# A change to a kernel

A Trainium2 kernel in raw Bass. Each change is traced through the code before it is run; then its result is given, and at the end why.

## The inputs

From the reference program:

~~~python
D_MODEL = 1024
BATCH = 1
SEQ = 512
DEPTH = 2
N_META = 16
HG_HEADS = 8
HG_KDIM = 128
HG_VDIM = 128
HG_WIDTH = HG_HEADS * HG_VDIM
HG_QK_WIDTH = HG_HEADS * HG_KDIM
CHUNK = 16
AT_HEADS = 8
AT_HEAD_DIM = 64
AT_WIDTH = AT_HEADS * 2 * AT_HEAD_DIM
MIX_WIDTH = HG_WIDTH + AT_WIDTH
Q_BLOCK = 128
ROPE_THETA = 10000.0
NORM_EPS = 1e-6
F_FLOOR = 1e-30
IN_COLS = (HG_QK_WIDTH, HG_QK_WIDTH, HG_QK_WIDTH, HG_WIDTH, HG_WIDTH,
           AT_WIDTH, AT_WIDTH, AT_WIDTH, AT_WIDTH)
IN_WIDTH = 9216
kernel_name = "hymba_hgrn2_diffattn_encoder"
_drawn_inputs = setup_inputs
def setup_inputs(seed: int = 0) -> dict:
    key = jax.random.key(seed)
    ks = jax.random.split(key, 10)
    f32 = jnp.float32
    return {
        "x": jax.random.normal(ks[0], (BATCH, SEQ, D_MODEL), f32),
        "meta_tokens": jax.random.normal(ks[1], (N_META, D_MODEL), f32),
        "norm_g": 1.0 + 0.02 * jax.random.normal(ks[2], (DEPTH, D_MODEL), f32),
        "w_in": jax.random.normal(ks[3], (DEPTH, D_MODEL, IN_WIDTH), f32) * D_MODEL ** -0.5,
        "hg_lb_logits": jax.random.normal(ks[4], (DEPTH, 2, HG_QK_WIDTH), f32),
        "hg_norm_g": 1.0 + 0.02 * jax.random.normal(ks[5], (DEPTH, HG_VDIM), f32),
        "diff_lambda": 0.1 * jax.random.normal(ks[6], (DEPTH, 4, AT_HEAD_DIM), f32),
        "diff_subln_g": 1.0 + 0.02 * jax.random.normal(ks[7], (DEPTH, 2 * AT_HEAD_DIM), f32),
        "w_out": jax.random.normal(ks[8], (DEPTH, MIX_WIDTH, D_MODEL), f32) * MIX_WIDTH ** -0.5,
        "final_norm_g": 1.0 + 0.02 * jax.random.normal(ks[9], (D_MODEL,), f32),
    }
def setup_inputs(seed=0):
    import zlib
    import numpy as np
    out = dict(_drawn_inputs(seed))
    spreads = {}
    factors = {'hg_norm_g': 4.737, 'diff_subln_g': 6.23, 'final_norm_g': 2.855}
    for name, (base, spread) in spreads.items():
        noise = np.random.default_rng([zlib.crc32(name.encode()), seed]).standard_normal(out[name].shape)
        drawn = base * np.exp(spread * noise) if base else spread * noise
        out[name] = jnp.asarray(drawn.astype(out[name].dtype))
    for name, factor in factors.items():
        out[name] = (out[name] * factor).astype(out[name].dtype)
    return out
~~~

## The kernel

This version passes the check below. Parts that the changes do not touch are left out, as marked.

~~~python
import math
from contextlib import ExitStack
import concourse.bass as bass
import numpy as np
from concourse import mybir
P = 128
DEPTH = 2
D_MODEL = 1024
N_META = 16
SEQ = 512
T = N_META + SEQ
HALF = T // 2
HG_HEADS = 8
AT_HEADS = 8
AT_HEAD_DIM = 64
HEADS = HG_HEADS + AT_HEADS
KT = D_MODEL // P
IN_TILES = 9216 // P
OUT_TILES = D_MODEL // P
NORM_EPS = 1e-6
F_FLOOR = 1e-30
ROPE_THETA = 10000.0
N_CHUNKS = SEQ // P
LEVELS = 8
META_LEVELS = 5
HG_TILES = ("zf", "zb", "q", "v", "g")
AT_TILES = ("aq", "ak", "av", "ag")
STAGE_USE = {"zf": 0, "zb": 1, "g": 2, "aq": 0, "ak": 1, "ag": 2}
TOTALS_AT = {}
# ... lines 30 to 33 left out
TOTALS = _at
EARLY_TILES = 4
EARLY_K = KT - 1
def layer_units():
    units = []
    for c in range(HEADS):
        units += [(what, c, i, c - 1) for i, what in enumerate(HG_TILES if c < HG_HEADS else AT_TILES)]
        if c == HG_HEADS + 1:
            units += [("outA", c, j, c - 1) for j in range(OUT_TILES)]
    units += [("outB", HEADS, j, HEADS - 1) for j in range(EARLY_TILES)]
    units += [("outB", HEADS, j, HEADS) for j in range(EARLY_TILES, EARLY_TILES + 2)]
    units += [("outC", HEADS, 0, HEADS)]
    return units + [("outB", HEADS, j, HEADS) for j in range(EARLY_TILES + 2, OUT_TILES)]
UNITS = layer_units()
LAYER_UNITS = len(UNITS)
FIRST_UNIT = {c: next(i for i, u in enumerate(UNITS) if u[1] == c and u[0] != "outA") for c in range(HEADS)}
OUT_A_END = max(i for i, u in enumerate(UNITS) if u[0] == "outA") + 1
OUT_B = UNITS.index(("outB", HEADS, 0, HEADS - 1))
OUT_LATE = OUT_B + EARLY_TILES
OUT_C = OUT_LATE + 2
TILE_ORDER = (EARLY_TILES, EARLY_TILES + 1, *range(EARLY_TILES), *range(EARLY_TILES + 2, OUT_TILES))
TURN_KEYS = LEVELS + 1
HG_STEPS = LEVELS + 5
AT_STEPS = 2 * 6 + 1
DECAY_STEP = TURN_KEYS + 1
HG_FEED = (2, 3, 3, 3, 3, 3, 4, 4, 3, 3, 3, 4, 2)
AT_FEED = (3, 3, 3, 2, 2, 3, 2, 3, 2, 3, 2, 2, 2)
LAST_FEED = (2, 2, 1, 1, 3, 3, 3, 3, 2, 3, 2, 2, 1)
STACK_AFTER = {FIRST_UNIT[c] + (12 if c == HG_HEADS + 1 else 6): c - HG_HEADS for c in range(HG_HEADS, HEADS)}
def steps_of(c):
    return HG_STEPS if c < HG_HEADS else AT_STEPS
def mix_step(c):
    return HG_STEPS - 2 if c < HG_HEADS else 3
def stack_step(c):
    return HG_STEPS - 2 if c < HG_HEADS else 2 * 5 - 1
def share_fed(c, s):
    shares = HG_FEED if c < HG_HEADS else AT_FEED if c < HEADS - 1 else LAST_FEED
    return sum(shares[:s + 1]) / sum(shares)
def fed_units(c):
    fed = [i for i, u in enumerate(UNITS) if u[3] == c]
    return fed[0], fed[-1] + 1
def pieces_per_unit(c):
    return EARLY_K if c == HEADS - 1 else KT
def pieces_by(c, s):
    if s < 0:
        return 0
    first, last = fed_units(c)
    pieces = (last - first) * pieces_per_unit(c)
    return round(share_fed(c, s) * pieces)
def units_after(c, s):
    first, _ = fed_units(c)
    n = pieces_per_unit(c)
    return range(first + pieces_by(c, s - 2) // n, first + pieces_by(c, s - 1) // n)
def unit_of(tile):
    return next(i for i, u in enumerate(UNITS) if u[0] == "outB" and u[2] == tile)
def units_left(c):
    return units_after(c, steps_of(c)) if c >= 0 else ()
# ... lines 91 to 103 left out
def units_not_followed(c):
    end = steps_of(c)
    late = [i for t in (end - 2, end - 1) for i in units_after(c, t)] if HG_HEADS < c < HEADS - 1 else []
    return [*late, *units_left(c)]
def encoder_trunk(nc, x_t, w_units, norm_g, lb_logits, hg_gain, lambdas, at_gain, final_g,
# ... lines 109 to 112 left out
    ALU = mybir.AluOpType
    ACT = mybir.ActivationFunctionType
    X = mybir.AxisListType.X
    N_RAW = 2
    N_CUT = 3
    ctx = ExitStack()
    with ctx:
        def sb(name, shape, dt=f32):
            return ctx.enter_context(nc.sbuf_tensor(name, shape, dt))
        def sem(name):
            return ctx.enter_context(nc.semaphore(name))
# ... lines 124 to 130 left out
        w_lo = sb("w_lo", [P, N_CUT, KT, P], f32r)
        masks = sb("masks", [P, LEVELS - 1, P], i32)
        ident = sb("ident", [P, P])
        ones = sb("ones", [P, P])
        cos_sin = sb("cos_sin", [P, 2, T])
# ... lines 136 to 144 left out
        stage = sb("stage", [P, 2, 2, T])
        gate_f = sb("gate_f", [P, 3, T])
        totals = sb("totals", [P, 3, TOTALS])
        decay = sb("decay", [P, 4, T])
        qkk = sb("qkk", [P, 2, 3, T])
        qk_dec = sb("qk_dec", [P, 2, 2, T])
        q_stack = sb("q_stack", [P, 2, T], f32r)
        k_stack = sb("k_stack", [P, 2, T], f32r)
        k_low = sb("k_low", [P, T], f32r)
        gates = sb("gates", [P, 2, T])
        v_t = sb("v_t", [P, T])
        v_main = sb("v_main", [P, N_CHUNKS, P])
        v_meta = sb("v_meta", [N_META, P])
        cols = sb("cols", [P, 2 * N_CHUNKS, P])
        state_f = sb("state_f", [P, N_CHUNKS, P])
        state_b = sb("state_b", [P, N_CHUNKS, P])
        lam_in = state_f[:, :, :].rearrange("p a (b d) -> p a b d", b=2)
        lam_prod = state_b[:, 0:DEPTH, :].rearrange("p a (b d) -> p (a b) d", b=2)
        score = sb("score", [P, N_CHUNKS, P])
        score_meta = sb("score_meta", [N_META, N_META])
        o_rows = sb("o_rows", [P, N_CHUNKS + 1, P])
        o_sums = sb("o_sums", [P, N_CHUNKS + 1])
        o_inv = sb("o_inv", [P, N_CHUNKS + 1])
        minus_half = sb("minus_half", [P, N_CHUNKS + 1])
        mixed_t = sb("mixed_t", [P, T])
        sq = mixed_t
# ... lines 171 to 175 left out
        proj = [ctx.enter_context(nc.psum_tensor(f"proj{i}", [P, 2, 512], f32)) for i in range(2)]
        pair = ctx.enter_context(nc.psum_tensor("pair", [P, 2, 512], f32))
        main = ctx.enter_context(nc.psum_tensor("main", [P, 512], f32))
        meta = ctx.enter_context(nc.psum_tensor("meta", [P, 512], f32))
        consts_in = sem("consts_in")
        x_in = [sem(f"x_in{k}") for k in range(KT)]
        gain_in = sem("gain_in")
        raw_in = [sem(f"raw_in{i}") for i in range(N_RAW)]
        out_stored = sem("out_stored")
        ones_set = sem("ones_set")
        hi_cut = sem("hi_cut")
        lo_cut = sem("lo_cut")
        unit_done = sem("unit_done")
        evacuated = [sem(f"evacuated{i}") for i in range(2)]
        stage_read = sem("stage_read")
        decay_set = sem("decay_set")
        qk_ready = sem("qk_ready")
# ... lines 193 to 195 left out
        v_turned = sem("v_turned")
        v_ready = sem("v_ready")
        k_turned = sem("k_turned")
        k_ready = sem("k_ready")
# ... lines 200 to 239 left out
        comps = (slice(0, AT_HEAD_DIM), slice(AT_HEAD_DIM, P))
        both = slice(0, HALF)
        def chunk(c):
            return slice(N_META + c * P, N_META + (c + 1) * P)
        def evac_count(t):
            return t // 2 + 1
        def last_out(l, j):
            return pair if j % 2 == 0 else proj[(l * LAYER_UNITS + OUT_C) % 2]
        def squares(j):
            return slice((j % N_CHUNKS) * P, (j % N_CHUNKS + 1) * P)
        def two(ap):
            return ap.rearrange("p (h n) -> p h n", h=2)
        def block_half(x, m, half):
            first = 0 if m < N_META else N_META
            return x[:, :, first:T].rearrange("p a (b h m) -> p a b h m", h=2, m=m)[:, :, :, half, :]
        def block_totals(a, m, half):
            n = (T if m <= N_META else SEQ) // m
            skip = 1 if m == N_META else 0
            src = gate_f[:, a, 0:T] if m == 1 else \
                totals[:, a, TOTALS_AT[m] + skip:TOTALS_AT[m] + n]
            return src.rearrange("p a (b h) -> p a b h", h=2)[:, :, :, half]
        def u_out(k):
            if k < 4:
                return decay[:, k, N_META:T]
            return qkk[:, (k - 4) // 2, (k - 4) % 2, N_META:T]
        block = ctx.enter_context(nc.Block())
        @block.sync
        def _(sp):
            def stack_other(a):
                sp.wait_ge(stack_hi, 4 * (a + 1))
                for comp, rows in enumerate(comps):
                    sp.dma_start(k_stack[comps[1 - comp], comp, :].bitcast(f32),
                                 k_stack[rows, comp, :].bitcast(f32)).then_inc(stacked, 16)
                sp.wait_ge(stack_lo, 4 * a + 2)
                for comp, rows in enumerate(comps):
                    sp.dma_start(q_stack[comps[1 - comp], comp, :].bitcast(f32), gate_f[rows, 2, :])\
                        .then_inc(stacked, 16)
# ... lines 277 to 279 left out
            for u in range(DEPTH * LAYER_UNITS):
                if u == N_RAW:
                    for dst, src in ((ident[:, :], identity), (lb[:, :, :], lb_logits), (g_hg[:, :], hg_gain),
                                     (g_at[:, :], at_gain), (g_final[:, :], final_g),
                                     (masks[:, :, :], level_masks), (cos_sin[:, :, :], rope),
                                     (lam_in[:, :, :, :], lambdas)):
                        sp.dma_start(dst, src).then_inc(consts_in, 16)
# ... lines 287 to 295 left out
        @block.gpsimd
        def _(pool):
            pool.memset(ones[:, :], 1.0).then_inc(ones_set, 1)
            pool.memset(eps_count[:, :], D_MODEL * NORM_EPS).then_inc(ones_set, 1)
            pool.memset(o_sums[:, :], 0.0).then_inc(ones_set, 1)
            pool.memset(minus_half[:, :], -0.5).then_inc(ones_set, 1)
            def cut_low(u):
                pool.wait_ge(hi_cut, u + 1)
                pool.tensor_tensor(w_lo[:, u % N_CUT, :, :], w_raw[:, u % N_RAW, :, :],
                                   w_hi[:, u % N_CUT, :, :].bitcast(f32), ALU.subtract)\
                    .then_inc(lo_cut, 1)
            def set_decay(l, c):
                g = l * HG_HEADS + c
                if g > 0:
                    pool.wait_ge(qk_ready, 10 * g)
                if c == 0:
                    pool.wait_ge(h_sq_summed, l + 1)
                pool.memset(decay[:, 1, :], 1.0).then_inc(decay_set, 1)
                pool.memset(decay[:, 3, :], 1.0).then_inc(decay_set, 1)
            def invert_rms(n):
                pool.wait_ge(sq_ready, n + 1)
                if n > 0:
                    pool.wait_ge(o_scaled, n)
                pool.tensor_scalar(o_inv[:, :], o_sums[:, :], P * NORM_EPS, None, ALU.add)\
                    .then_inc(pool_step, 1)
                pool.wait_ge(pool_step, n + 1)
                pool.tensor_tensor(o_inv[:, :], o_inv[:, :], minus_half[:, :], ALU.pow)\
                    .then_inc(o_inv_ready, 1)
            def cut_mixed(n):
                pool.wait_ge(mix_hi_ready, n + 1)
                pool.tensor_tensor(mix_lo[:, n % 8, :], mixed_t[:, :],
                                   mix_hi[:, n % 8, :].bitcast(f32), ALU.subtract)\
                    .then_inc(mix_lo_ready, 1)
# ... lines 329 to 332 left out
                def follow(units):
                    for i in units:
                        if base + i + N_CUT < DEPTH * LAYER_UNITS:
                            cut_low(base + i + N_CUT)
# ... lines 337 to 351 left out
        def _(act):
            own = [0]
            first_squares = [0]
            def step(ins):
                own[0] += 1
                ins.then_inc(act_step, 1)
                return own[0]
            def cut_high(u):
                act.wait_ge(raw_in[u % N_RAW], 16 * (u // N_RAW + 1))
                if u >= N_CUT:
                    act.wait_ge(unit_done, u - N_CUT + 1)
                act.activation(w_hi[:, u % N_CUT, :, :], w_raw[:, u % N_RAW, :, :], ACT.Copy)\
                    .then_inc(hi_cut, 1)
            def square_h(n, k):
                tile = k
                if n == 0:
                    act.wait_ge(x_in[k], 16)
                else:
                    l, tile = n - 1, TILE_ORDER[k]
                    if tile < EARLY_TILES - 1:
                        act.wait_ge(last_added, l * (EARLY_TILES - 1) + tile + 1)
                    else:
                        t = l * LAYER_UNITS + (OUT_C if tile == EARLY_TILES - 1 else unit_of(tile))
                        act.wait_ge(evacuated[t % 2], evac_count(t))
                if k >= 4:
                    act.wait_ge(h_sq_added, n * (KT - 2) + max(k - 4, 1))
                act.activation(decay[:, k % 4, :], h[:, tile, :], ACT.Square).then_inc(h_sq, 1)
            def root(n):
                act.wait_ge(h_sq_summed, n + 1)
                act.activation(two(sq[:, :]), pair[:, :, both], ACT.Sqrt, bias=eps_count[:, :])\
                    .then_inc(root_ready, 1)
            def load_root_table():
                step(act.activation(warm[:, :], eps_count[:, :], ACT.Sqrt))
            def set_decay(l, c):
                g = l * HG_HEADS + c
                act.wait_ge(stage_read, 3 * (l * HEADS + c) + 2)
                if g > 0:
                    act.wait_ge(qk_ready, 10 * g)
                act.activation(decay[:, 0:4:2, :], gate_f[:, 0:2, :], ACT.Copy).then_inc(decay_set, 1)
                act.activation(gate_f[:, 2, :], gate_f[:, 0, :], ACT.Copy).then_inc(decay_set, 1)
            def cut_u(l):
                for k in range(KT):
                    act.wait_ge(u_ready, l * KT + k + 1)
                    act.activation(u_hi[:, k, :], qk_dec[:, (k % 4) // 2, k % 2, :], ACT.Copy)\
                        .then_inc(u_hi_ready, 1)
            def evacuate(l, i):
# ... lines 398 to 401 left out
                if what not in ("outA", "outB", "outC"):
# ... lines 403 to 409 left out
                    if what in ("zf", "zb"):
# ... lines 411 to 416 left out
                        act.wait_ge(done, evac_count(t))
                        act.activation(qkk[:, c % 2, 1 + d, :], stage[:, use % 2, 1, :], ACT.Copy,
                                       scale=one_minus_lb[:, l, row:row + 1]).then_inc(k_scaled, 1)
                    elif what == "q":
                        act.activation(two(qkk[:, c % 2, 0, :]), src, ACT.Copy).then_inc(done, 1)
                    elif what in ("v", "av"):
                        act.activation(two(v_t[:, :]), src, ACT.Copy).then_inc(done, 1)
                    elif what in ("g", "ag"):
                        if what == "g":
                            step(act.activation(a, src, ACT.Sigmoid))
                        else:
                            step(act.activation(a, src, ACT.Tanh, scale=0.5))
                        act.activation(b, src, ACT.Copy).then_inc(done, 1)
                    else:
                        act.activation(a, src, ACT.Copy,
                                       scale=AT_HEAD_DIM ** -0.5 if what == "aq" else 1.0)\
                            .then_inc(done, 1)
                if t + N_CUT < DEPTH * LAYER_UNITS:
                    cut_high(t + N_CUT)
            def copy_v(n):
                act.wait_ge(v_turned, n + 1)
                step(act.activation(v_main[:, :, :], main[:, :].rearrange("p (c n) -> p c n", c=4), ACT.Copy))
                act.activation(v_meta[:, :], meta[0:N_META, 0:P], ACT.Copy).then_inc(v_ready, 1)
            def scale_output(n):
                act.wait_ge(o_inv_ready, n + 1)
                for j in range(N_CHUNKS + 1):
                    rows = P if j < N_CHUNKS else N_META
                    ins = act.activation(o_rows[0:rows, j, :], o_rows[0:rows, j, :], ACT.Copy,
                                         scale=o_inv[0:rows, j:j + 1])
                    if j < N_CHUNKS:
                        step(ins)
                    else:
                        ins.then_inc(o_scaled, 1)
            def copy_diagonal(g):
                act.wait_ge(level_done, g * LEVELS + 1)
                act.activation(score[:, :, :], pair[:, 0, :].rearrange("p (c n) -> p c n", c=N_CHUNKS),
                               ACT.Copy).then_inc(level_read, 1)
            def hgrn(l, c, s):
                n, g = l * HEADS + c, l * HG_HEADS + c
                if s == 1:
                    copy_diagonal(g)
                if s == 2 and c > 0:
                    scale_output(n - 1)
                if s == TURN_KEYS:
                    copy_v(n)
                    act.wait_ge(k_turned, 2 * g + 1)
                    act.activation(cols[:, 0:4, :], pair[:, 0, :].rearrange("p (c n) -> p c n", c=4),
                                   ACT.Copy).then_inc(k_ready, 1)
                if s == TURN_KEYS + 1:
                    act.wait_ge(k_turned, 2 * g + 2)
                    step(act.activation(cols[:, 4:7, :],
                                        pair[:, 1, 0:3 * P].rearrange("p (c n) -> p c n", c=3), ACT.Copy))
                    act.activation(cols[0:N_META, 7, :], meta[0:N_META, 0:P], ACT.Copy)\
                        .then_inc(k_ready, 1)
                if s == HG_STEPS - 1:
                    if n > 0:
                        act.wait_ge(o_turned, 2 * n)
                    act.wait_ge(o_done, g + 1)
                    step(act.activation(o_rows[:, 0:N_CHUNKS, :],
                                        main[:, :].rearrange("p (c n) -> p c n", c=4), ACT.Copy))
                    act.activation(o_rows[0:N_META, N_CHUNKS, :], meta[0:N_META, 0:P], ACT.Copy)\
                        .then_inc(o_taken, 1)
                    act.wait_ge(o_taken, n + 1)
                    for j in range(N_CHUNKS + 1):
                        rows = P if j < N_CHUNKS else N_META
                        ins = act.activation(cols[0:rows, j, :], o_rows[0:rows, j, :], ACT.Square,
                                             accum_out=o_sums[0:rows, j:j + 1])
                        if j < N_CHUNKS:
                            step(ins)
                        else:
                            ins.then_inc(sq_ready, 1)
            def attend(l, c, s):
                n, a = l * HEADS + c, l * AT_HEADS + c - HG_HEADS
                i, comp = s // 2, s % 2
                if i < 5:
                    rows = P if i < 4 else N_META
                    if comp == 0 and i >= 2:
                        act.wait_ge(p_ready, a * 5 + i - 1)
                    act.wait_ge(max_ready, a * 10 + 2 * i + comp + 1)
                    act.activation(two(decay[0:rows, 2 * (i % 2) + comp, :]), pair[0:rows, :, both],
                                   ACT.Exp, bias=neg_max[0:rows, i % 2, comp:comp + 1],
                                   accum_out=row_sum[0:rows, i % 2, comp:comp + 1]).then_inc(exp_done, 1)
                if s == 1:
                    copy_v(n)
                if comp == 0 and 2 <= i < 7:
                    j = i - 2
                    rows = P if j < 4 else N_META
                    if j == 0:
                        act.wait_ge(o_turned, 2 * n)
                        act.wait_ge(mix_lo_ready, n)
                    act.wait_ge(pv_done, a * 5 + j + 1)
                    inv = row_inv[0:rows, j % 2, 0:1]
                    act.activation(o_rows[0:rows, j, :], meta[0:rows, 0:P], ACT.Copy, scale=inv)\
                        .then_inc(pv_read if j < 4 else o_taken, 1)
                    if j < 4:
                        act.wait_ge(pv_read, a * 4 + j + 1)
                    else:
                        act.wait_ge(o_taken, n + 1)
                        act.wait_ge(act_step, first_squares[0])
                    act.activation(sq[0:rows, squares(j)], o_rows[0:rows, j, :], ACT.Square,
                                   accum_out=o_sums[0:rows, j:j + 1]).then_inc(act_step if j < 4 else sq_ready, 1)
                    if j < 4:
                        own[0] += 1
                    if j == 0:
                        first_squares[0] = own[0]
                if comp == 1 and 1 <= i < 6:
                    j = i - 1
                    rows = P if j < 4 else N_META
                    act.wait_ge(p_turned, a * 5 + j + 1)
                    step(act.activation(cols[:, 0:4, 0:rows],
                                        main[:, :].rearrange("p (c n) -> p c n", c=4)[:, :, 0:rows],
                                        ACT.Copy))
                    act.activation(cols[0:N_META, 4, 0:rows], meta[0:N_META, 0:rows], ACT.Copy)\
                        .then_inc(pt_ready, 1)
            def stack_high(l, c):
                a = l * AT_HEADS + c - HG_HEADS
                act.wait_ge(stage_read, 3 * (l * HEADS + c) + 2)
                for i, stack in enumerate((q_stack, k_stack)):
                    for comp, rows in enumerate(comps):
                        act.activation(stack[rows, comp, :], gate_f[rows, i, :], ACT.Copy)\
                            .then_inc(stack_hi, 1)
            def round_mixed(l, c):
                n = l * HEADS + c
                if c >= HG_HEADS:
                    act.wait_ge(unit_done, l * LAYER_UNITS + OUT_A_END)
                act.wait_ge(mixed, n + 1)
                act.activation(mix_hi[:, c % 8, :], mixed_t[:, :], ACT.Copy).then_inc(mix_hi_ready, 1)
            act.wait_ge(ones_set, 4)
            load_root_table()
            for k in range(KT):
                square_h(0, k)
            cut_high(0)
            root(0)
            for u in range(1, N_CUT):
                cut_high(u)
# ... lines 552 to 589 left out
        def _(dve):
            own = [0]
            def step(ins):
                own[0] += 1
                ins.then_inc(dve_step, 1)
                return own[0]
            def after(w):
                dve.wait_ge(dve_step, w)
# ... lines 598 to 637 left out
            def add_squares(n, k):
                dve.wait_ge(h_sq, n * KT + k + 1)
                if k > 1:
                    dve.wait_ge(h_sq_added, n * (KT - 2) + k - 1)
                dve.tensor_tensor(sq[:, :], decay[:, 0, :] if k == 1 else sq[:, :], decay[:, k % 4, :],
                                  ALU.add).then_inc(h_sq_added, 1)
            def invert_roots(n):
                dve.wait_ge(root_ready, n + 1)
                after(step(dve.reciprocal(sq[:, :], sq[:, :])))
# ... lines 647 to 661 left out
            def norm_out():
                invert_roots(DEPTH)
                for k in range(KT):
                    dve.scalar_tensor_tensor(u_out(k), h[:, k, N_META:T], g_final[:, k:k + 1],
                                             sq[:, N_META:T], ALU.mult, ALU.mult).then_inc(out_ready, 1)
            def follow(l, i):
# ... lines 668 to 708 left out
                else:
# ... lines 710 to 715 left out
                    if c > HG_HEADS:
                        dve.wait_ge(stack_lo, 4 * (l * AT_HEADS + c - HG_HEADS))
                    dve.tensor_tensor(gate_f[:, d, :], a, b, ALU.add).then_inc(stage_read, 1)
            def stack_low(a):
                for i, stack in enumerate((q_stack, k_stack)):
                    for comp, rows in enumerate(comps):
                        dve.wait_ge(stack_hi, 4 * a + 2 * i + comp + 1)
                        low = gate_f[rows, 2, :] if i == 0 else k_low[rows, :]
                        dve.tensor_tensor(low, gate_f[rows, i, :], stack[rows, comp, :].bitcast(f32),
                                           ALU.subtract).then_inc(stack_lo, 1)
            def copy_level(g, lv):
                dve.wait_ge(level_done, g * LEVELS + lv + 1)
                src = pair[:, lv % 2, :].rearrange("p (c n) -> p c n", c=N_CHUNKS)
                dve.wait_ge(level_read, g * LEVELS + lv)
                mask = masks[:, lv - 1, :].unsqueeze(1).to_broadcast([P, N_CHUNKS, P])
                dve.copy_predicated(score[:, :, :], mask, src).then_inc(level_read, 1)
            def copy_meta_levels(g):
                dve.wait_ge(level_done, g * LEVELS + META_LEVELS)
                w = step(dve.tensor_copy(score_meta[:, :], meta[0:N_META, 0:N_META]))
                for lv in range(1, META_LEVELS):
                    after(w)
                    ins = dve.copy_predicated(score_meta[:, :], masks[0:N_META, lv - 1, 0:N_META],
                                              meta[0:N_META, lv * N_META:(lv + 1) * N_META])
                    if lv < META_LEVELS - 1:
                        w = step(ins)
                    else:
                        ins.then_inc(meta_read, 1)
            last_decay = {}
            def level_products(g, c, lv, copied=None):
                m = 2 ** (lv - 1)
                qkk_c, dst = qkk[:, c % 2, :, :], qk_dec[:, lv % 2, :, :]
                if lv == 1:
                    if c > 0:
                        dve.wait_ge(o_done, g)
                    dve.wait_ge(decay_set, 4 * (g + 1))
                if lv >= 2:
                    dve.wait_ge(level_done, g * LEVELS + lv - 1)
                    after(last_decay["second"])
                step(dve.tensor_tensor(block_half(dst, m, 1), block_half(qkk_c[:, 0:3:2, :], m, 1),
                                       block_half(decay[:, 0:2, :], m, 1), ALU.mult))
                if lv >= 2:
                    after(last_decay["first"])
                dve.tensor_tensor(block_half(dst, m, 0), block_half(qkk_c[:, 0:2, :], m, 0),
# ... lines 759 to 769 left out
                def spread(a, half):
                    t = block_totals(a, m, half)
                    return t.unsqueeze(3).to_broadcast([P, 2, n_pairs, m])
# ... lines 773 to 776 left out
            def chain_back(g):
                dve.wait_ge(kv_done, 2 * g + 1)
                w = step(dve.tensor_copy(state_b[:, 3, :], pair[:, 0, 3 * P:4 * P]))
                at = TOTALS_AT[P]
                for j in (2, 1, 0):
                    after(w)
                    w = step(dve.scalar_tensor_tensor(state_b[:, j, :], state_b[:, j + 1, :],
                                                      totals[:, 1, at + j:at + j + 1],
                                                      pair[:, 0, j * P:(j + 1) * P], ALU.mult, ALU.add))
# ... lines 786 to 798 left out
            def scale_output(n):
                dve.wait_ge(o_inv_ready, n + 1)
                rows = o_rows[:, 0:N_CHUNKS, :]
                step(dve.tensor_tensor(rows, rows, o_inv[:, 0:N_CHUNKS].unsqueeze(2)
                                       .to_broadcast([P, N_CHUNKS, P]), ALU.mult))
                rows = o_rows[0:N_META, N_CHUNKS, :]
                dve.tensor_scalar(rows, rows, o_inv[0:N_META, N_CHUNKS:N_CHUNKS + 1], None, ALU.mult)\
                    .then_inc(o_scaled, 1)
            def gate_main(l, c):
                n = l * HEADS + c
                gain = g_hg[:, l:l + 1] if c < HG_HEADS else g_at[:, l:l + 1]
                dve.wait_ge(o_turned, 2 * n + 1)
                dve.wait_ge(stage_read, 3 * n + 3)
                if n > 0:
                    dve.wait_ge(mix_lo_ready, n)
                step(dve.scalar_tensor_tensor(mixed_t[:, N_META:T], main[:, :], gain,
                                              gates[:, c % 2, N_META:T], ALU.mult, ALU.mult))
            def gate_meta(l, c):
                gain = g_hg[:, l:l + 1] if c < HG_HEADS else g_at[:, l:l + 1]
                dve.wait_ge(o_turned, 2 * (l * HEADS + c) + 2)
                dve.scalar_tensor_tensor(mixed_t[:, 0:N_META], meta[:, 0:N_META], gain,
                                         gates[:, c % 2, 0:N_META], ALU.mult, ALU.mult).then_inc(mixed, 1)
            def hgrn(l, c, s):
                n, g = l * HEADS + c, l * HG_HEADS + c
                if s == 0:
                    dve.wait_ge(k_scaled, 2 * (g + 1))
                    dve.tensor_tensor(qk_dec[:, 0, 1, :], qkk[:, c % 2, 1, :], qkk[:, c % 2, 2, :],
                                      ALU.add).then_inc(qk_ready, 1)
                elif s < LEVELS:
                    level_products(g, c, s, copied=s - 2 if s >= META_LEVELS else None)
                    if 3 <= s < META_LEVELS:
                        copy_level(g, s - 2)
                    if s - 2 == META_LEVELS - 1:
                        copy_meta_levels(g)
                elif s == LEVELS:
                    dve.wait_ge(level_done, g * LEVELS + 7)
                    after(last_decay["first"])
                    dve.tensor_tensor(qk_dec[:, 0, :, :], qkk[:, c % 2, 0:3:2, :], decay[:, 0:2, :],
                                      ALU.mult).then_inc(qk_ready, 1)
                    copy_level(g, LEVELS - 2)
                elif s == TURN_KEYS:
                    copy_level(g, LEVELS - 1)
                    dve.tensor_tensor(qk_dec[:, 1, :, :], qkk[:, c % 2, 0:2, :], decay[:, 2:4, :],
                                      ALU.mult).then_inc(qk_ready, 1)
                    if c > 0:
                        gate_main(l, c - 1)
                elif s == TURN_KEYS + 1:
                    chain_back(g)
                elif s == TURN_KEYS + 2:
                    chain_forward(g)
                    if c > 0:
                        gate_meta(l, c - 1)
            def row_max(a, i, comp):
                rows = P if i < 4 else N_META
                dve.wait_ge(s_done, a * 10 + 2 * i + comp + 1)
                dve.tensor_reduce(neg_max[0:rows, i % 2, comp:comp + 1], pair[0:rows, :, both],
                                  axis=mybir.AxisListType.XY, op=ALU.max, negate=True)\
                    .then_inc(max_ready, 1)
            def attend(l, c, s):
                a = l * AT_HEADS + c - HG_HEADS
                i, comp = s // 2, s % 2
                if i < 5:
                    row_max(a, i, comp)
                if s == 1:
                    scale_output(l * HEADS + c - 1)
                elif s == 2:
                    gate_main(l, c - 1)
                    gate_meta(l, c - 1)
                if comp == 0 and 1 <= i < 6:
                    j = i - 1
                    r = slice(0, P if j < 4 else N_META)
                    dve.wait_ge(exp_done, a * 10 + 2 * j + 2)
                    w = step(dve.reciprocal(row_inv[r, j % 2, :], row_sum[r, j % 2, :]))
                    after(w)
                    w = step(dve.scalar_tensor_tensor(row_inv[r, j % 2, 1:2], row_inv[r, j % 2, 1:2],
                                                      lam[r, l:l + 1], row_sum[r, j % 2, 0:1],
                                                      ALU.mult, ALU.mult))
                    if j >= 2:
                        dve.wait_ge(p_turned, a * 5 + j - 1)
                    after(w)
                    e0, e1 = decay[r, 2 * (j % 2), :], decay[r, 2 * (j % 2) + 1, :]
                    dve.scalar_tensor_tensor(qk_dec[r, j % 2, 0, :], e1, row_inv[r, j % 2, 1:2], e0,
                                             ALU.mult, ALU.add).then_inc(p_ready, 1)
# ... lines 882 to 913 left out
        def _(pe):
# ... lines 915 to 950 left out
            def feed(l, c, s):
                first, _ = fed_units(c)
                in_unit = pieces_per_unit(c)
                for q in range(pieces_by(c, s - 1), pieces_by(c, s)):
                    piece(l, first + q // in_unit, q % in_unit)
            def sum_squares(n):
                if n == 0:
                    pe.wait_ge(ones_set, 4)
                pe.wait_ge(h_sq_added, (n + 1) * (KT - 2))
                for b, cols_n in enumerate(halves):
                    pe.matmul(pair[:, b, both], ones[:, :], sq[:, cols_n], start=True, stop=False)
                pe.wait_ge(h_sq, (n + 1) * KT)
                for b, cols_n in enumerate(halves):
                    ins = pe.matmul(pair[:, b, both], ones[:, :], decay[:, (KT - 1) % 4, cols_n],
                                    start=False, stop=True)
                ins.then_inc(h_sq_summed, 1)
            def turn_v(l, c):
                if l == 0 and c == 0:
                    pe.wait_ge(consts_in, 16 * 8)
                t = l * LAYER_UNITS + FIRST_UNIT[c] + (3 if c < HG_HEADS else 2)
                pe.wait_ge(evacuated[t % 2], evac_count(t))
                if l * HEADS + c > 0:
                    pe.wait_ge(o_taken, l * HEADS + c)
                for j in range(N_CHUNKS):
                    pe.transpose(main[:, j * P:(j + 1) * P], v_t[:, chunk(j)], ident[:, :])
                pe.transpose(meta[0:N_META, 0:P], v_t[:, 0:N_META], ident[:, :]).then_inc(v_turned, 1)
            def level(g, c, lv):
                pe.wait_ge(qk_ready, g * 10 + lv + 1)
                if lv >= 2:
                    pe.wait_ge(level_read, g * LEVELS + lv - 1)
                q = qkk[:, c % 2, 0, :] if lv == 0 else qk_dec[:, lv % 2, 0, :]
                k = qk_dec[:, lv % 2, 1, :]
                if lv < META_LEVELS:
                    pe.matmul(meta[0:N_META, lv * N_META:(lv + 1) * N_META], k[:, 0:N_META],
                              q[:, 0:N_META], start=True, stop=True)
                for j in range(N_CHUNKS):
                    ins = pe.matmul(pair[:, lv % 2, j * P:(j + 1) * P], k[:, chunk(j)], q[:, chunk(j)],
                                    start=True, stop=True)
                ins.then_inc(level_done, 1)
            def turn_main(n):
                pe.wait_ge(o_scaled, n + 1)
                for j in range(N_CHUNKS):
                    ins = pe.transpose(main[:, j * P:(j + 1) * P], o_rows[:, j, :], ident[:, :])
                ins.then_inc(o_turned, 1)
            def turn_meta(n):
                pe.transpose(meta[:, 0:N_META], o_rows[0:N_META, N_CHUNKS, :], ident[0:N_META, 0:N_META])\
                    .then_inc(o_turned, 1)
            def hgrn(l, c, s):
                n, g = l * HEADS + c, l * HG_HEADS + c
                if 1 <= s <= LEVELS:
                    if s == 1 and n > 0:
                        pe.wait_ge(o_taken, n)
                        if c > 0:
                            pe.wait_ge(states_ready, g)
                    level(g, c, s - 1)
                    if s == LEVELS:
                        pe.wait_ge(meta_read, g + 1)
                        turn_v(l, c)
                elif s == TURN_KEYS:
                    pe.wait_ge(qk_ready, g * 10 + 9)
                    pe.wait_ge(level_read, g * LEVELS + 7)
                    for j in range(N_CHUNKS):
                        ins = pe.transpose(pair[:, 0, j * P:(j + 1) * P], qk_dec[:, 0, 1, chunk(j)],
                                           ident[:, :])
                    ins.then_inc(k_turned, 1)
                    pe.wait_ge(v_ready, n + 1)
                    if c > 0:
                        turn_main(n - 1)
                elif s == TURN_KEYS + 1:
                    pe.wait_ge(qk_ready, g * 10 + 10)
                    pe.wait_ge(level_read, g * LEVELS + 8)
                    for j in range(N_CHUNKS - 1):
                        pe.transpose(pair[:, 1, j * P:(j + 1) * P], qk_dec[:, 1, 1, chunk(j)], ident[:, :])
                    pe.transpose(meta[0:N_META, 0:P], qk_dec[:, 1, 1, 0:N_META], ident[:, :])\
                        .then_inc(k_turned, 1)
                    pe.wait_ge(k_ready, 2 * g + 1)
                    for j in range(N_CHUNKS):
                        ins = pe.matmul(pair[:, 0, j * P:(j + 1) * P], cols[:, j, :], v_main[:, j, :],
                                        start=True, stop=True)
                    ins.then_inc(kv_done, 1)
                elif s == TURN_KEYS + 2:
                    pe.wait_ge(k_ready, 2 * g + 2)
                    pe.matmul(pair[:, 1, 0:P], cols[0:N_META, 7, :], v_meta[:, :], start=True, stop=True)
                    for j in range(N_CHUNKS - 1):
                        ins = pe.matmul(pair[:, 1, (j + 1) * P:(j + 2) * P], cols[:, 4 + j, :],
                                        v_main[:, j, :], start=True, stop=True)
                    ins.then_inc(kv_done, 1)
                    if c > 0:
                        turn_meta(n - 1)
                elif s == HG_STEPS - 1:
                    pe.wait_ge(states_ready, g + 1)
                    if c > 0:
                        pe.wait_ge(mixed, n)
                    for j in range(N_CHUNKS):
                        out = main[:, j * P:(j + 1) * P]
                        pe.matmul(out, score[:, j, :], v_main[:, j, :], start=True, stop=False)
                        pe.matmul(out, qk_dec[:, 0, 0, chunk(j)], state_f[:, j, :], start=False,
                                  stop=(j == 3))
                        if j < 3:
                            pe.matmul(out, qk_dec[:, 1, 0, chunk(j)], state_b[:, j + 1, :],
                                      start=False, stop=True)
                    out = meta[0:N_META, 0:P]
                    pe.matmul(out, score_meta[:, :], v_meta[:, :], start=True, stop=False)
                    pe.matmul(out, qk_dec[:, 1, 0, 0:N_META], state_b[:, 0, :], start=False, stop=True)\
                        .then_inc(o_done, 1)
            def attend(l, c, s):
                n, a = l * HEADS + c, l * AT_HEADS + c - HG_HEADS
                i, comp = s // 2, s % 2
                if s == 0:
                    pe.wait_ge(stacked, 16 * 4 * (a + 1))
                    pe.wait_ge(stack_lo, 4 * (a + 1))
                    if c == HG_HEADS:
                        pe.wait_ge(states_ready, (l + 1) * HG_HEADS)
                if i < 5:
                    rows = P if i < 4 else N_META
                    cs = chunk(i) if i < 4 else slice(0, N_META)
                    part = comps[comp]
                    if s > 0:
                        pe.wait_ge(exp_done, a * 10 + s)
                    for b, keys in enumerate(halves):
                        pe.matmul(pair[0:rows, b, both], q_stack[:, comp, cs], k_stack[:, comp, keys],
                                  start=True, stop=False)
                        ins = pe.matmul(pair[0:rows, b, both], q_stack[part, comp, cs], k_low[part, keys],
                                        start=False, stop=True)
                    ins.then_inc(s_done, 1)
                if s == 1:
                    turn_v(l, c)
                if s == 2:
                    pe.wait_ge(v_ready, n + 1)
                    turn_main(n - 1)
                    turn_meta(n - 1)
                if comp == 0 and 2 <= i < 7:
                    j = i - 2
                    rows = P if j < 4 else N_META
                    pe.wait_ge(pt_ready, a * 5 + j + 1)
                    for kk in range(4):
                        pe.matmul(meta[0:rows, 0:P], cols[:, kk, 0:rows], v_main[:, kk, :],
                                  start=(kk == 0), stop=False)
                    pe.matmul(meta[0:rows, 0:P], cols[0:N_META, 4, 0:rows], v_meta[:, :],
                              start=False, stop=True).then_inc(pv_done, 1)
                if comp == 1 and 1 <= i < 6:
                    j = i - 1
                    rows = P if j < 4 else N_META
                    if j == 0:
                        pe.wait_ge(mixed, n)
                    else:
                        pe.wait_ge(pv_read, a * 4 + j)
                    pe.wait_ge(p_ready, a * 5 + j + 1)
                    p = qk_dec[0:rows, j % 2, 0, :]
                    for kk in range(4):
                        pe.transpose(main[:, kk * P:kk * P + rows], p[:, chunk(kk)], ident[0:rows, 0:rows])
                    pe.transpose(meta[0:N_META, 0:rows], p[:, 0:N_META], ident[0:rows, 0:rows])\
                        .then_inc(p_turned, 1)
            sum_squares(0)
# ... lines 1105 to 1159 left out
    for lv in range(1, LEVELS):
        level[(s ^ t) >= 2 ** (lv - 1)] = lv
    masks = np.stack([(level == lv) for lv in range(1, LEVELS)], axis=1).astype(np.int32)
# ... lines 1163 to 1166 left out
    pair = (row % AT_HEAD_DIM) // 2
    rope[:, 0] = np.cos(ang)[pair]
    rope[:, 1] = np.sin(ang)[pair] * np.where(row % 2 == 0, -1.0, 1.0)[:, None]
    return masks, np.eye(P, dtype=np.float32), rope
def kernel(x, meta_tokens, norm_g, w_in, hg_lb_logits, hg_norm_g, diff_lambda, diff_subln_g,
# ... lines 1172 to 1177 left out
    tokens = np.concatenate([meta_tokens, x[0]], axis=0)
    masks, identity, rope = constants()
    arrays = {
        "x_t": tokens.T.reshape(KT, P, T).transpose(1, 0, 2),
# ... lines 1182 to 1188 left out
        "final_g": final_norm_g.reshape(KT, P).T,
        "level_masks": masks,
        "identity": identity,
        "rope": rope,
    }
    arrays = {k: np.ascontiguousarray(v) for k, v in arrays.items()}
    nc = bacc.Bacc("TRN2", target_bir_lowering=False, num_devices=1)
    args = [nc.dram_tensor(k, v.shape, mybir.dt.from_np(v.dtype), kind="ExternalInput").ap()
            for k, v in arrays.items()]
    out = nc.dram_tensor("out_t", (KT, P, SEQ), mybir.dt.float32, kind="ExternalOutput").ap()
    encoder_trunk(nc, *args, out)
    r = run_bass_kernel_spmd(nc, [arrays], core_ids=[0])
    return r.results[0]["out_t"].reshape(D_MODEL, SEQ).T.reshape(1, SEQ, D_MODEL)
~~~

## The check

Each version is built for the chip and then run in the instruction-level simulator with its race detector on. The run must end, and the outputs must be finite and agree with the reference within bounds. A version can fail by a data race, a semaphore race, a deadlock, NaN or inf, wrong values, a read of memory that it has not written, or a refusal by the build. The simulator fills memory that was never written with NaN and refuses most reads of bytes that still belong to an earlier tile.

## Change 1, to the kernel above

~~~diff
--- before.py
+++ after.py
@@ -150,18 +150,18 @@
         qk_dec = sb("qk_dec", [P, 2, 2, T])
         q_stack = sb("q_stack", [P, 2, T], f32r)
         k_stack = sb("k_stack", [P, 2, T], f32r)
-        k_low = sb("k_low", [P, T], f32r)
+        k_low = sb("k_low", [P, 2, T], f32r)
         gates = sb("gates", [P, 2, T])
         v_t = sb("v_t", [P, T])
         v_main = sb("v_main", [P, N_CHUNKS, P])
-        v_meta = sb("v_meta", [N_META, P])
+        v_meta = sb("v_meta", [P, P])
         cols = sb("cols", [P, 2 * N_CHUNKS, P])
         state_f = sb("state_f", [P, N_CHUNKS, P])
         state_b = sb("state_b", [P, N_CHUNKS, P])
         lam_in = state_f[:, :, :].rearrange("p a (b d) -> p a b d", b=2)
         lam_prod = state_b[:, 0:DEPTH, :].rearrange("p a (b d) -> p (a b) d", b=2)
         score = sb("score", [P, N_CHUNKS, P])
-        score_meta = sb("score_meta", [N_META, N_META])
+        score_meta = sb("score_meta", [P, P])
         o_rows = sb("o_rows", [P, N_CHUNKS + 1, P])
         o_sums = sb("o_sums", [P, N_CHUNKS + 1])
         o_inv = sb("o_inv", [P, N_CHUNKS + 1])
@@ -183,6 +183,7 @@
         raw_in = [sem(f"raw_in{i}") for i in range(N_RAW)]
         out_stored = sem("out_stored")
         ones_set = sem("ones_set")
+        pads_set = sem("pads_set")
         hi_cut = sem("hi_cut")
         lo_cut = sem("lo_cut")
         unit_done = sem("unit_done")
@@ -299,6 +300,11 @@
             pool.memset(eps_count[:, :], D_MODEL * NORM_EPS).then_inc(ones_set, 1)
             pool.memset(o_sums[:, :], 0.0).then_inc(ones_set, 1)
             pool.memset(minus_half[:, :], -0.5).then_inc(ones_set, 1)
+            pool.memset(v_meta[:, :], 0.0).then_inc(pads_set, 1)
+            pool.memset(score_meta[:, :], 0.0).then_inc(pads_set, 1)
+            pool.memset(cols[:, 7, :], 0.0).then_inc(pads_set, 1)
+            pool.memset(o_rows[:, N_CHUNKS, :], 0.0).then_inc(pads_set, 1)
+            pool.memset(k_low[:, :, :].bitcast(f32), 0.0).then_inc(pads_set, 1)
             def cut_low(u):
                 pool.wait_ge(hi_cut, u + 1)
                 pool.tensor_tensor(w_lo[:, u % N_CUT, :, :], w_raw[:, u % N_RAW, :, :],
@@ -436,7 +442,7 @@
             def copy_v(n):
                 act.wait_ge(v_turned, n + 1)
                 step(act.activation(v_main[:, :, :], main[:, :].rearrange("p (c n) -> p c n", c=4), ACT.Copy))
-                act.activation(v_meta[:, :], meta[0:N_META, 0:P], ACT.Copy).then_inc(v_ready, 1)
+                act.activation(v_meta[0:N_META, :], meta[0:N_META, 0:P], ACT.Copy).then_inc(v_ready, 1)
             def scale_output(n):
                 act.wait_ge(o_inv_ready, n + 1)
                 for j in range(N_CHUNKS + 1):
@@ -542,6 +548,7 @@
                 act.wait_ge(mixed, n + 1)
                 act.activation(mix_hi[:, c % 8, :], mixed_t[:, :], ACT.Copy).then_inc(mix_hi_ready, 1)
             act.wait_ge(ones_set, 4)
+            act.wait_ge(pads_set, 5)
             load_root_table()
             for k in range(KT):
                 square_h(0, k)
@@ -720,7 +727,7 @@
                 for i, stack in enumerate((q_stack, k_stack)):
                     for comp, rows in enumerate(comps):
                         dve.wait_ge(stack_hi, 4 * a + 2 * i + comp + 1)
-                        low = gate_f[rows, 2, :] if i == 0 else k_low[rows, :]
+                        low = gate_f[rows, 2, :] if i == 0 else k_low[rows, comp, :]
                         dve.tensor_tensor(low, gate_f[rows, i, :], stack[rows, comp, :].bitcast(f32),
                                            ALU.subtract).then_inc(stack_lo, 1)
             def copy_level(g, lv):
@@ -731,10 +738,10 @@
                 dve.copy_predicated(score[:, :, :], mask, src).then_inc(level_read, 1)
             def copy_meta_levels(g):
                 dve.wait_ge(level_done, g * LEVELS + META_LEVELS)
-                w = step(dve.tensor_copy(score_meta[:, :], meta[0:N_META, 0:N_META]))
+                w = step(dve.tensor_copy(score_meta[0:N_META, 0:N_META], meta[0:N_META, 0:N_META]))
                 for lv in range(1, META_LEVELS):
                     after(w)
-                    ins = dve.copy_predicated(score_meta[:, :], masks[0:N_META, lv - 1, 0:N_META],
+                    ins = dve.copy_predicated(score_meta[0:N_META, 0:N_META], masks[0:N_META, lv - 1, 0:N_META],
                                               meta[0:N_META, lv * N_META:(lv + 1) * N_META])
                     if lv < META_LEVELS - 1:
                         w = step(ins)
@@ -993,7 +1000,7 @@
                     ins = pe.transpose(main[:, j * P:(j + 1) * P], o_rows[:, j, :], ident[:, :])
                 ins.then_inc(o_turned, 1)
             def turn_meta(n):
-                pe.transpose(meta[:, 0:N_META], o_rows[0:N_META, N_CHUNKS, :], ident[0:N_META, 0:N_META])\
+                pe.transpose(meta[:, 0:P], o_rows[:, N_CHUNKS, :], ident[:, :])\
                     .then_inc(o_turned, 1)
             def hgrn(l, c, s):
                 n, g = l * HEADS + c, l * HG_HEADS + c
@@ -1030,7 +1037,7 @@
                     ins.then_inc(kv_done, 1)
                 elif s == TURN_KEYS + 2:
                     pe.wait_ge(k_ready, 2 * g + 2)
-                    pe.matmul(pair[:, 1, 0:P], cols[0:N_META, 7, :], v_meta[:, :], start=True, stop=True)
+                    pe.matmul(pair[:, 1, 0:P], cols[:, 7, :], v_meta[:, :], start=True, stop=True)
                     for j in range(N_CHUNKS - 1):
                         ins = pe.matmul(pair[:, 1, (j + 1) * P:(j + 2) * P], cols[:, 4 + j, :],
                                         v_main[:, j, :], start=True, stop=True)
@@ -1049,9 +1056,9 @@
                         if j < 3:
                             pe.matmul(out, qk_dec[:, 1, 0, chunk(j)], state_b[:, j + 1, :],
                                       start=False, stop=True)
-                    out = meta[0:N_META, 0:P]
+                    out = meta[:, 0:P]
                     pe.matmul(out, score_meta[:, :], v_meta[:, :], start=True, stop=False)
-                    pe.matmul(out, qk_dec[:, 1, 0, 0:N_META], state_b[:, 0, :], start=False, stop=True)\
+                    pe.matmul(out, qk_dec[:, 1, 0, 0:P], state_b[:, 0, :], start=False, stop=True)\
                         .then_inc(o_done, 1)
             def attend(l, c, s):
                 n, a = l * HEADS + c, l * AT_HEADS + c - HG_HEADS
@@ -1064,13 +1071,12 @@
                 if i < 5:
                     rows = P if i < 4 else N_META
                     cs = chunk(i) if i < 4 else slice(0, N_META)
-                    part = comps[comp]
                     if s > 0:
                         pe.wait_ge(exp_done, a * 10 + s)
                     for b, keys in enumerate(halves):
                         pe.matmul(pair[0:rows, b, both], q_stack[:, comp, cs], k_stack[:, comp, keys],
                                   start=True, stop=False)
-                        ins = pe.matmul(pair[0:rows, b, both], q_stack[part, comp, cs], k_low[part, keys],
+                        ins = pe.matmul(pair[0:rows, b, both], q_stack[:, comp, cs], k_low[:, comp, keys],
                                         start=False, stop=True)
                     ins.then_inc(s_done, 1)
                 if s == 1:
@@ -1081,12 +1087,11 @@
                     turn_meta(n - 1)
                 if comp == 0 and 2 <= i < 7:
                     j = i - 2
-                    rows = P if j < 4 else N_META
                     pe.wait_ge(pt_ready, a * 5 + j + 1)
                     for kk in range(4):
-                        pe.matmul(meta[0:rows, 0:P], cols[:, kk, 0:rows], v_main[:, kk, :],
+                        pe.matmul(meta[:, 0:P], cols[:, kk, :], v_main[:, kk, :],
                                   start=(kk == 0), stop=False)
-                    pe.matmul(meta[0:rows, 0:P], cols[0:N_META, 4, 0:rows], v_meta[:, :],
+                    pe.matmul(meta[:, 0:P], cols[:, 4, :], v_meta[:, :],
                               start=False, stop=True).then_inc(pv_done, 1)
                 if comp == 1 and 1 <= i < 6:
                     j = i - 1
@@ -1192,7 +1197,7 @@
         "rope": rope,
     }
     arrays = {k: np.ascontiguousarray(v) for k, v in arrays.items()}
-    nc = bacc.Bacc("TRN2", target_bir_lowering=False, num_devices=1)
+    nc = bacc.Bacc("TRN2", target_bir_lowering=False, num_devices=1, dynamic_dma_scratch_size=4096)
     args = [nc.dram_tensor(k, v.shape, mybir.dt.from_np(v.dtype), kind="ExternalInput").ap()
             for k, v in arrays.items()]
     out = nc.dram_tensor("out_t", (KT, P, SEQ), mybir.dt.float32, kind="ExternalOutput").ap()
~~~

### Trace

1. The hunks in order.
 - `k_low` [P,T] becomes [P,2,T]; `v_meta` and `score_meta` become [P,P].
 - New semaphore `pads_set`.
 - Pool: five memsets (`v_meta`, `score_meta`, `cols[:,7]`, `o_rows[:,4]`, `k_low`), each incrementing `pads_set`.
 - ACT: `copy_v` narrows to `v_meta[0:N_META]`, and the prologue waits for `pads_set` 5.
 - DVE: `stack_low` writes `k_low[rows, comp, :]`; `copy_meta_levels` writes the 16x16 corner.
 - PE: `turn_meta` writes `meta[:, 0:P]` with K=128. The state matmul takes `cols[:, 7, :]`. The output matmuls write `meta[:, 0:P]`. The second score matmul has K=128. The PV matmuls write all 128 rows.
 - Builder: `dynamic_dma_scratch_size=4096`.

2. Space per partition. `k_low` grows by 528*4 = 2112 bytes. `v_meta` was already 512 bytes wide. `score_meta` goes from 64 to 512 bytes, which is 448 more. Growth is 2560 bytes. The new scratch argument is 4096; the Trainium skill gives 16 KiB as the SWDGE descriptor scratch, so up to 12288 bytes are released. The printed DMAs are on `sp`, which is HWDGE and has no SBUF descriptor ring. No printed Pool instruction is a DMA. The full total cannot be formed.

3. Are the pads written before any use? Pool issues five memsets with no wait, so `pads_set` ends at 5. ACT executes `act.wait_ge(pads_set, 5)` before `load_root_table()` and `square_h(0, 0)`. No Pool wait precedes the memsets, so no cycle forms. PE does not wait on `pads_set`, but `sum_squares(0)` waits for `h_sq` 8, which ACT raises only after its wait. All padded reads by PE come later in its stream. DVE's first write of `score_meta` waits for `level_done` 5, which descends from PE. Its `k_low` writes wait on `stack_hi`, from ACT. ACT's own writes of `cols`, `o_rows` and `v_meta` follow its wait. Every writer and reader is ordered after the five increments.

4. Do the zero rows survive? `v_meta` is next written by `v_meta[0:N_META, :]`, so rows 16 to 127 stay 0. `score_meta` is written only at [0:16,0:16]. For `cols` index 7, ACT writes `cols[0:N_META, 7, :]`; the other writes are 0:4, 4:7, `cols[0:N_META, 4, ...]` and squares for j = 0..4. For `o_rows` index 4, the writers use `o_rows[0:N_META, N_CHUNKS, :]`, `o_rows[0:rows, j, :]` with rows = 16, and the two `scale_output` forms with 16 rows. The zeros hold in the printed lines through head 31.

5. Second score matmul. `q_stack[:, 0, :]` holds q-high in rows 0:64 and, by DMA, q-low in 64:128. `k_low[:, 0, :]` holds k-low in rows 0:64 and the memset zeros in 64:128. The sum is q-high times k-low plus q-low times 0, equal to the old value as q-low is finite and stored before `stacked` reaches 64*(a+1). For comp 1, DVE writes rows 64:128 of index 1 and rows 0:64 are zero. Moving width is 264, inside one bank, and both tiles start at partition 0.

6. Can the next head overwrite `k_low` early? Each slot's nonzero half is written after its own `stack_hi` count, which ACT raises after writing the matching `k_stack` half. The matching score matmul pair reads `k_stack` first, then `k_low`. The omitted placing of `stack_high` governs both the same way, but the `k_low` read is the later of the pair. Before the change comp 0 read `k_low[0:64]` in that same later matmul, and now it reads the index 0 copy there. The write cells and the last reader of each are unchanged; the extra rows read are never rewritten. The new hazard set is therefore empty.

7. Is the memset into `k_low` legal? It is a Pool write to SBUF, viewed as `f32`, aligned at 4 bytes. Whether the build demands that an f32r matmul operand be produced as f32r is something the Trainium skill does not say. `q_stack` and `k_stack`, also f32r operands, are filled by DMAs through `.bitcast(f32)`, though a DMA is not a memset. Zero has no rounding. This remains the small build risk.

8. State matmul at `TURN_KEYS + 2`. `cols[:, 7, :]` is [128,128], with rows 16 to 127 zero, against `v_meta` likewise zero. The result equals the K=16 product. PE waits `k_ready` 2g+2, after ACT's write of rows 0:16, and `v_ready` n+1 came at `TURN_KEYS`.

9. Output matmuls. `score_meta` columns 16 to 127 give zero in rows 16 to 127 of `meta[:, 0:P]`. The second adds `qk_dec[:, 1, 0, 0:P]` times `state_b[:, 0, :]`, giving finite unused rows there. That slice was written whole by DVE, counted in `qk_ready` 10g+10. ACT reads `meta[0:N_META, 0:P]`, whose rows have the old value. Accumulation uses the same region twice with start then no start; the full 128 partitions are covered by the start. `qk_dec` columns 16:128 were already read by the j=0 matmul before `o_done`, so the release point holds.

10. Does the wider `meta` write hit a reader in quadrants 1 to 3? The printed readers are `gate_meta`, reading `meta[:, 0:N_META]`, and ACT's PV copy. For c > 0, `pe.wait_ge(mixed, n)` precedes the output matmuls. For l=1, c=0 the previous `gate_meta(0, 15)` increments `mixed` to 16. ACT's `round_mixed` waits for that before `mix_hi_ready`, and layer 0's last output units need that mix before layer 1 can have its inputs. The matmul side lies in the omitted `piece`, so this rests on dataflow, but `level` and `turn_v` for that head already write quadrant 0 of the same bank, which `gate_meta` also reads, and do so earlier.

11. `turn_meta`. The identity matmul of `o_rows[:, 4, :]` writes columns 0:16 with the transposed rows and 16:128 with zeros. In `hgrn` the earlier content of `meta` was the turned keys, read by ACT before `k_ready` 2g+2, waited just above. In `attend` s=2 the content is the turned v, closed by `pe.wait_ge(v_ready, n + 1)`. `gate_meta` still reads only 0:16.

12. PV, trip j=0 (s=4): PE waits `pt_ready` 5a+1. ACT has written `cols[:, 0:4, 0:128]` and `cols[0:16, 4, 0:128]`. Rows 16 to 127 of `cols[:, 4, :]` hold the turned keys of an HGRN head, written by `cols[:, 4:7, :]`, finite; they meet zero rows of `v_meta`. Middle trip j=2 is alike. Trip j=4 (s=12): ACT writes only columns 0:16, PE reads 0:128, and columns 16 to 127 are finite leftovers of j=3, landing in rows 16 to 127 of `meta`, unread because rows = 16. ACT's write of `cols` for j+1 waits `p_turned` 5a+j+2, raised by PE behind the PV matmuls of j, and matmuls complete in program order.

13. Bank hand-over in PV. At j=4 the wide write touches quadrants that ACT read at j=3. PE passed `pe.wait_ge(pv_read, a * 4 + j)` with j=4 at s=11, so that read is over. At j=0 `gate_meta(n-1)` is over by `pe.wait_ge(mixed, n)` at s=3. Within one group, `start=(kk == 0)` opens all four quadrants and the last matmul covers the same ones.

14. Weighing. Every padded row is zero or meets a zero row, and every extra output row is finite and unread. The riskiest new access is the PV read of `cols[:, 4, :]` over rows never written by attention; it is closed by the HGRN write `cols[:, 4:7, :]` together with the zero rows of `v_meta`. Residual risk is a builder refusal over the f32r memset or the scratch argument. The forecast is a pass.

Verdict before the run: it passes the check (chance of passing: 87 in 100).

### Result

The version passed the check. It also gave the right result on a Trainium2 chip.

## Why change 1 passed

A near version failed with a data race:

~~~text
RaceCondition: Serialization hazard (Pool instruction with Q7 core 4 writing SBUF partitions 64-79 then Pool instruction with Q7 core 0 writing SBUF partitions 64-79): the earlier instruction is Pool instruction #12 and engine Pool is only synchronized with Pool instructions through #4 when the current instruction issues; two Q7 cores both reading, or both writing, the same 16 SBUF partitions at the same time can corrupt data and hang the Pool engine (seen on trn2 hardware). Make the Pool engine wait for the earlier instruction's completion before it issues the current one.
Earlier instruction:
[cut]
~~~

From that version to this one:

~~~diff
--- before.py
+++ after.py
@@ -305,6 +305,5 @@
             pool.memset(cols[:, 7, :], 0.0).then_inc(pads_set, 1)
             pool.memset(o_rows[:, N_CHUNKS, :], 0.0).then_inc(pads_set, 1)
-            for comp in range(2):
-                pool.memset(k_low[comps[1 - comp], comp, :].bitcast(f32), 0.0).then_inc(pads_set, 1)
+            pool.memset(k_low[:, :, :].bitcast(f32), 0.0).then_inc(pads_set, 1)
             def cut_low(u):
                 pool.wait_ge(hi_cut, u + 1)
@@ -550,5 +549,5 @@
                 act.activation(mix_hi[:, c % 8, :], mixed_t[:, :], ACT.Copy).then_inc(mix_hi_ready, 1)
             act.wait_ge(ones_set, 4)
-            act.wait_ge(pads_set, 6)
+            act.wait_ge(pads_set, 5)
             load_root_table()
             for k in range(KT):
~~~

The place most easily broken is the new run of Pool memsets, which issue with no wait between them. Each Q7 core takes 16 partitions counted from the operand's start partition (a settled fact). The Trainium skill's GPSIMD page adds that a core may start the next Pool instruction while others still work on the last.

The near version cleared `k_low[comps[1 - comp], comp, :]`. For comp 0 that starts at partition 64, so core 0 writes 64-79. A memset starting at 0 has core 4 on 64-79. The message names exactly this: core 4, then core 0, both writing 64-79. The pair is likely the `o_rows[:, N_CHUNKS, :]` memset, then the comp 0 one. The bytes differ; the rule, from the message, concerns shared partitions.

Here `pool.memset(k_low[:, :, :].bitcast(f32), 0.0)` starts at 0, like the other printed Pool operands. Core k therefore meets the same 16 partitions each time, and its own work stays in order. The extra halves it clears are later written by `stack_low`, whose `stack_hi` waits descend from ACT's `pads_set` wait. That wait is now for 5, matching five increments, where the near version had six.

The trace in hindsight. The forecast was right. Step 3 carries the ordering of the pads before every use, and steps 4, 5, 8 and 12 carry the arithmetic of the zero rows.

The trace never tested neighbouring Pool memsets against each other. Step 3 notes "five memsets with no wait" but does not ask which Q7 core serves which partitions, and step 14 names the PV read as the riskiest access. The main risk was thus left unclosed, though it holds.

The result settles the doubts of steps 2, 7 and 14 about space, the scratch argument and the f32r memset. Step 10 rested partly on the left-out `piece`, and step 6 on the unseen placing of `stack_high`.

To carry over. When unsynchronised Pool instructions are added, compare the operands' start partitions: if they differ, check whether two different Q7 cores fall on the same 16 partitions, even where the bytes are disjoint.
